# A change to a kernel

A Trainium2 kernel in raw Bass. Each change is traced through the code before it is run; then its result is given, and at the end why.

## The inputs

From the reference program:

~~~python
D_MODEL = 1024
BATCH = 1
SEQ = 1024
DEPTH = 1
CHUNK = 64
MAX_STREAM_CHUNKS = 64
POOL_WINDOWS = (2, 4, 8, 16)
POOL_GROUPS = len(POOL_WINDOWS)
D_POOL = D_MODEL // 2
POOL_GW = D_POOL // POOL_GROUPS
D_CONV = D_MODEL // 2
CONV_WIDTH = 31
N_HEADS = 8
QK_NOPE = 64
QK_ROPE = 32
V_HEAD = 64
Q_LORA = 384
KV_LORA = 256
ROPE_THETA = 10000.0
Q_BLOCK = 128
N_BRANCH = 3
OFF_CONV = D_POOL
OFF_Q = OFF_CONV + 2 * D_CONV
OFF_KV = OFF_Q + Q_LORA
OFF_KR = OFF_KV + KV_LORA
OFF_GATE = OFF_KR + QK_ROPE
D_IN = OFF_GATE + N_BRANCH * D_MODEL
IN_SPLITS = (OFF_CONV, OFF_Q, OFF_KV, OFF_KR, OFF_GATE)
N_EXPERTS = 16
N_GROUPS = 4
EXPERTS_PER_GROUP = N_EXPERTS // N_GROUPS
TOPK_GROUPS = 1
TOP_K = 2
D_EXPERT = 512
MOE_BLOCK = 128
D_PLE = 256
DEEPNORM_ALPHA = (2 * DEPTH) ** 0.25
DEEPNORM_BETA = (8 * DEPTH) ** -0.25
LN_EPS = 1e-5
RMS_EPS = 1e-6
CTX_LEN = 256
GRID_W = 64
ATTN_HEADS = 4
ATTN_HEAD_DIM = 64
ATTN_V_DIM = 2 * ATTN_HEAD_DIM
ATTN_V_W = ATTN_HEADS * ATTN_V_DIM
def setup_inputs(seed=0):
    out = dict(first_inputs(seed))
    for name, value in second_inputs(seed + 1).items():
        if name != "x":
            out[name + "_2"] = value
    return out
def setup_inputs(seed=0):
    import zlib
    import numpy as np
    out = dict(_drawn_inputs(seed))
    spreads = {}
    factors = {'conv_ln_b': 2.713,
     'q_norm_g': 3.519,
     'kv_norm_g': 3.328,
     'norm_post_ffn_2': 4.045,
     'lambda_q2_2': 5.23,
     'lambda_k2_2': 3.92,
     'subln_g_2': 2.773}
    for name, (base, spread) in spreads.items():
        noise = np.random.default_rng([zlib.crc32(name.encode()), seed]).standard_normal(out[name].shape)
        drawn = base * np.exp(spread * noise) if base else spread * noise
        out[name] = jnp.asarray(drawn.astype(out[name].dtype))
    for name, factor in factors.items():
        out[name] = (out[name] * factor).astype(out[name].dtype)
    return out
~~~

## The kernel

This version passes the check below. Parts that the changes do not touch are left out, as marked.

~~~python
from contextlib import ExitStack
import numpy as np
import concourse.bass as bass
from concourse import mybir
F32 = mybir.dt.float32
I32 = mybir.dt.int32
F32R = mybir.dt.float32r
ALU = mybir.AluOpType
ACT = mybir.ActivationFunctionType
AX = mybir.AxisListType.X
P = 128
S = 1024
# ... lines 13 to 18 left out
SA = S + CTX
NH1, NOPE, ROPE, VH = 8, 64, 32, 64
QD = NOPE + ROPE
# ... lines 22 to 25 left out
NE, NG, EPG = 16, 4, 4
# ... lines 27 to 40 left out
    at = 0
# ... lines 42 to 55 left out
BASE = 2560
UPPER = BASE + 20672
class Chain:
    def __init__(self, eng, sem, start=0):
        self.eng, self.sem, self.start, self.n = eng, sem, start, 0
# ... lines 61 to 65 left out
    def step(self, ins):
        self.did(ins)
        self.wait()
class Core:
    def __init__(self, nc, ctx, ins, out):
        self.nc, self.ins, self.out = nc, ins, out
# ... lines 72 to 75 left out
        self.arena = ctx.enter_context(nc.sbuf_tensor("arena", [P, UPPER], F32))
        self.ps = ctx.enter_context(nc.psum_tensor("banks", [P, 8, HALF], F32))
    def open_upper(self, ctx, name, dt=F32, first=UPPER, end=ARENA):
        self.regions[first] = end, ctx.enter_context(self.nc.sbuf_tensor(name, [P, end - first], dt))
    def place(self, at, *shape, parts=P, dt=None):
        n = int(np.prod(shape))
        first, end, tensor = 0, UPPER, self.arena
        for x in self.regions:
            if first < x <= at:
                first, (end, tensor) = x, self.regions[x]
        assert at + n <= end, (at, shape)
        v = tensor[0:parts, at - first:at - first + n]
        if dt is not None:
            v = v.bitcast(dt)
        if len(shape) == 2:
            v = v.rearrange("p (a b) -> p a b", a=shape[0])
        elif len(shape) == 3:
            v = v.rearrange("p (a b c) -> p a b c", a=shape[0], b=shape[1])
        return v
    def col(self, name, a=0, b=None):
        at, n = COLS[name]
        return self.arena[:, at + a:at + (n if b is None else b)]
    def semaphore(self, name):
        sem = self.nc.alloc_semaphore(name)
# ... lines 100 to 152 left out
    for out, turn in ((sin_arg, 0.0), (cos_arg, 0.25)):
        chain.step(v.tensor_scalar(out, ang, float(1 / two_pi), turn, ALU.mult, ALU.add))
        chain.step(v.tensor_scalar(out, out, magic, magic, ALU.add, ALU.subtract))
    for out, turn, tmp in ((sin_arg, 0.0, pos_i.bitcast(F32)), (cos_arg, 0.25, pos_i.bitcast(F32))):
# ... lines 157 to 161 left out
def norm_and_modulation(core, x_at, xhat_dram, hT, at, mod_dram, trig_dram):
    nc, ps = core.nc, core.ps
    sem = lambda n: core.semaphore("n1_" + n)
# ... lines 165 to 177 left out
    row = core.place(at, HALF)
    bias = core.place(at + HALF, HALF)
# ... lines 180 to 185 left out
    with nc.Block() as block:
# ... lines 187 to 247 left out
        def _(a):
# ... lines 249 to 254 left out
            for b in range(2):
# ... lines 256 to 258 left out
                for k in range(ND):
                    n = ND * b + k
                    a.wait_ge(turned, n + 1)
                    a.activation(hT[:, k, b * HALF:(b + 1) * HALF], ps[:, n % 6, :], ACT.Identity,
                                 bias=core.col("ln_in_b", k, k + 1),
                                 scale=core.col("ln_in_g", k, k + 1)).then_inc(taken, 1)
# ... lines 265 to 272 left out
    def __init__(self, v, core, m, tapped, made=None):
        self.v, self.core, self.z, self.acc, self.tapped = v, core, m["z"], m["acc"], tapped
# ... lines 275 to 277 left out
        v, core, k = self.v, self.core, self.made[ch]
# ... lines 279 to 290 left out
        for _ in range(n):
# ... lines 292 to 299 left out
        for _ in range(SLOT):
# ... lines 301 to 303 left out
def first_projections(core, m):
    nc, ps, hT, u, z, acc, lat = core.nc, core.ps, m["hT"], m["u"], m["z"], m["acc"], m["lat"]
    sem = lambda n: core.semaphore("in_" + n)
    loaded, high_made, low_made, taken = ([sem(f"{n}{i}") for i in range(2)] for n in (
        "w", "high", "low", "taken"))
    done, cleared, h_high, h_low = map(sem, ("done", "cleared", "h_high", "h_low"))
# ... lines 310 to 312 left out
    at = m["split"]
# ... lines 314 to 318 left out
    with nc.Block() as block:
# ... lines 320 to 332 left out
        def _(pe):
# ... lines 334 to 337 left out
            for j in range(2):
                pe.wait_ge(low_made[j], 1)
                for k in range(ND):
                    pe.wait_ge(h_low, k + 1)
# ... lines 342 to 353 left out
        def _(a):
            def high(k):
                a.activation(rounded(hh[:, k, :]), hT[:, k, :], ACT.Copy).then_inc(h_high, 1)
            def split(i, j):
# ... lines 358 to 360 left out
                a.activation(rounded(fl(wh[j])), fl(w[j]), ACT.Copy).then_inc(high_made[j], 1)
# ... lines 362 to 392 left out
        def _(v):
            def low(k):
                v.wait_ge(h_high, k + 1)
                v.tensor_tensor(rounded(hl[:, k, :]), hT[:, k, :], plain(hh[:, k, :]),
                                ALU.subtract).then_inc(h_low, 1)
# ... lines 398 to 445 left out
def heads_and_branches(core, m):
    nc, ps, lat, u, acc, vt = core.nc, core.ps, m["lat"], m["u"], m["acc"], m["vt"]
    sem = lambda n: core.semaphore("hb_" + n)
# ... lines 449 to 451 left out
    (uq_loaded, ukv_loaded, pw_loaded, trig_loaded, rows_stored, squared, geared, summed, rooted, inverted, scaled,
     made, turned, levels, pooled, mixed, added, centred, squared_c, var_summed, var_rooted, var_inverted, normed,
     shaped, pool_steps) = map(sem, (
# ... lines 455 to 457 left out
    at = m["free"]
# ... lines 459 to 471 left out
    col = lambda t, c: t[:, c * HALF:(c + 1) * HALF]
# ... lines 473 to 481 left out
    with nc.Block() as block:
# ... lines 483 to 520 left out
        def _(pe):
# ... lines 522 to 530 left out
            def sums(b, tiles, ready, first):
                for k, rows in enumerate(tiles):
                    pe.wait_ge(ready, first + k + 1)
                    for c in range(2):
                        t = pe.matmul(ps[:, b + c, :], core.col("ones"), col(rows, c), start=(k == 0),
                                      stop=(k == len(tiles) - 1), skip_group_check=True)
                return t
            unit(KSWAP, 1, lambda k, c: core.col("swap")[0:ROPE, 0:ROPE],
                 lambda k, c: col(lat[0:ROPE, 5, :], c), ROPE)
            sums(0, sq[0:3], squared, 0).then_inc(summed, 1)
            sums(2, sq[3:5], squared, 3).then_inc(summed, 1)
# ... lines 542 to 558 left out
            sums(2, sqc, squared_c, 0).then_inc(var_summed, 1)
# ... lines 560 to 572 left out
        def _(a):
            def evict(n):
# ... lines 575 to 579 left out
                if n == KSWAP:
                    t = a.activation(halves(ksw), src[0:ROPE], ACT.Copy)
                elif n < UV:
                    t = a.activation(halves(dest[n]), src, ACT.Copy)
                elif n < POOLED:
                    t = a.activation(vt[:, 2 * (n - UV):2 * (n - UV) + 2, :], src, ACT.Copy)
                else:
                    g = n - POOLED
                    t = a.activation(halves(u[:, g, PADU:]), src, ACT.Copy, scale=core.col("pool_scale", g, g + 1))
                t.then_inc(out["act"], 1)
            def root(dst, b, n, eps, done):
                a.activation(halves(dst), ps[:, b:b + 2, :], ACT.Sqrt, bias=core.col(eps),
                             scale=1.0 / n).then_inc(done, 1)
            for k in range(5):
                a.activation(sq[k], lat[:, k, :], ACT.Square).then_inc(squared, 1)
            for x, n in enumerate((3 * P, 2 * P)):
                a.wait_ge(summed, x + 1)
# ... lines 597 to 608 left out
            for k in range(4):
                a.wait_ge(normed, k + 1)
                a.activation(acc[:, k, :], acc[:, k, :], ACT.Silu, bias=core.col("conv_ln_b", k, k + 1),
                             scale=core.col("conv_ln_g", k, k + 1)).then_inc(shaped, 1)
# ... lines 613 to 616 left out
        def _(v):
# ... lines 618 to 629 left out
            def invert(x, ready, count, done):
                v.wait_ge(ready, count)
                v.reciprocal(rs[x], rs[x]).then_inc(done, 1)
# ... lines 633 to 661 left out
            for k in range(4):
                v.wait_ge(centred, k + 1)
                v.tensor_tensor(acc[:, k, :], acc[:, k, :], rs[0], ALU.mult).then_inc(normed, 1)
        @block.gpsimd
        def _(g):
            c = Chain(g, pool_steps)
            def rope(raw, sw, rows):
                c.did(g.tensor_tensor(raw, raw, cos_t[0:rows], ALU.mult))
                c.step(g.tensor_tensor(sw, sw, sin_t[0:rows], ALU.mult))
# ... lines 671 to 683 left out
                                core.col("pool_inv", 16 * grp, 16 * grp + 16), ALU.mult).then_inc(pooled, 1)
            g.wait_ge(trig_loaded, 16 * 16)
            wait_evicted(g, KSWAP)
            rope(lat[0:ROPE, 5, :], ksw, ROPE)
            for x in range(2):
                wait_evicted(g, QSWAP + x)
                rope(qraw[x], qsw[x], P)
def latent_attention(core, m):
    nc, ps, vt, oT = core.nc, core.ps, m["vt"], m["oT"]
# ... lines 693 to 703 stand in the diff
    scale = float(QD) ** -0.5
    N = 2 * NT
    G = N * NH1 // 2
    where = lambda g: (g // N, g % N // 2, g % 2)
    with nc.Block() as block:
        @block.sync
        def _(sp):
            for t in range(NT):
                sp.dma_start(vt[:, t, :], m["v1"][t]).then_inc(v_loaded[t], 16)
            sp.wait_ge(h_low, ND)
            for it in range(1, NH1 // 2):
                if it >= 2:
                    sp.wait_ge(scored, N * (it - 1))
# ... lines 717 to 721 left out
        def _(g):
            for x in range(ND):
                g.tensor_copy(rounded(hh[:, x, :]), hT[:, x, :]).then_inc(h_high, 1)
                g.wait_ge(h_high, x + 1)
                g.tensor_tensor(rounded(hl[:, x, :]), hT[:, x, :], plain(hh[:, x, :]),
                                ALU.subtract).then_inc(h_low, 1)
        @block.tensor
        def _(pe):
            def scores(g):
                it, i, j = where(g)
                x = it % 2
                if i == 0:
                    pe.wait_ge(q_loaded[x][j], 64 * (it // 2 + 1))
                if g >= 2:
                    pe.wait_ge(exped, g - 1)
                keys = (i + 1) * P
                for c in range(0, keys, HALF):
                    wd = min(HALF, keys - c)
                    t = pe.matmul(ps[:, 2 * j + c // HALF, 0:wd], m["q1"][x][j][:, i * P:(i + 1) * P],
                                  m["k1"][x][j][:, c:c + wd], start=True, stop=True)
# ... lines 742 to 775 stand in the diff
            def bias(g):
                _, i, j = where(g)
                v.wait_ge(scored, g + 1)
                row = flat2(ps, 2 * j)
# ... lines 780 to 815 stand in the diff
                if g >= 2:
# ... lines 817 to 827 stand in the diff
    sem = lambda n: core.semaphore("mg_" + n)
    p_loaded, stored = ([sem(f"{n}{i}") for i in range(2)] for n in ("p", "stored"))
    g_loaded = m["wg_loaded"]
    high_made, low_made, gates_made, gated, made, used, ready, steps = map(sem, (
        "high", "low", "gates_made", "gated", "made", "used", "ready", "steps"))
    GW, PW, NU, NB = GATE_W, 12 * P + 4, 6, 3
    piece = lambda t, b: t[:, b * ND * P:(b + 1) * ND * P]
    hh, hl = m["hh"], m["hl"]
    at = m["split"]
    wh, wl = core.place(at, GW), core.place(at + GW, GW)
    at = m["free"]
# ... lines 839 to 845 left out
    with nc.Block() as block:
# ... lines 847 to 896 left out
        def _(a):
            def split(it, j):
                a.wait_ge(g_loaded[j], it * 16 + 16)
                for b in range(NB):
                    a.activation(rounded(piece(wh, b)), piece(wg[j], b), ACT.Copy).then_inc(high_made, 1)
            split(0, 0)
            def turn(it, j, nxt):
                n0 = it * (2 * NU) + j * NU
                a.wait_ge(p_loaded[j], it * 16 + 16)
                for n in range(NU):
                    b = n % 3
                    a.wait_ge(gates_made, n0 + n + 1)
                    a.wait_ge(used, n0 + n + 9)
                    a.activation(sg[(n + j * NU) % NSG], ps[:, n, :], ACT.Sigmoid,
                                 bias=wp[j][:, 12 * P + b:12 * P + b + 1]).then_inc(gated, 1)
                if nxt:
                    split(*nxt)
            with a.Fori(0, last) as it:
                turn(it, 0, (it, 1))
                turn(it, 1, (it + 1, 0))
            turn(last, 0, (last, 1))
            turn(last, 1, None)
        @block.vector
        def _(v):
# ... lines 921 to 927 left out
            def turn(ch, it, j, nxt):
                n0 = it * (2 * NU) + j * NU
                v.wait_ge(stored[j], it * 16)
                for n in range(NU):
                    c, b = n // 3, n % 3
                    if nxt and n == NU - NSG:
                        split(*nxt)
                    v.wait_ge(gated, n0 + n + 1)
                    v.wait_ge(made, n0 + n + 1)
                    ch.wait()
                    v.wait_ge(ready, it * 4 + 2 * j + c)
                    v.tensor_tensor(part[min(b, 1)], sg[(n + j * NU) % NSG], ps[:, 6 + n % 2, :],
                                    ALU.mult).then_inc(used, 1)
                    if b:
                        v.wait_ge(used, n0 + n + 13)
                    if b == 1:
                        ch.did(v.tensor_tensor(part[0], part[0], part[1], ALU.add))
                    elif b == 2:
                        v.tensor_tensor(out[j][:, c * HALF:(c + 1) * HALF], part[0], part[1],
                                        ALU.add).then_inc(ready, 1)
            with v.Fori(0, last) as it:
                ch = Chain(v, steps, it * 4)
                turn(ch, it, 0, (it, 1))
                turn(ch, it, 1, (it + 1, 0))
# ... lines 952 to 962 left out
def output_and_norm(core, m):
    nc, ps = core.nc, core.ps
    sem = lambda n: core.semaphore("og_" + n)
# ... lines 966 to 968 left out
    (weights, made, taken, var_ready, rstd_ready, h_ready, turned, moved, routed, kept, steps, pool_steps,
     ada_loaded, cols_loaded, w_high, w_low, m_high, m_low, scaled) = map(
        sem, ("weights", "made", "taken", "var", "rstd", "h_ready", "turned", "moved", "routed", "kept", "steps",
              "pool_steps", "ada", "cols", "w_high", "w_low", "m_high", "m_low", "scaled"))
    at = m["low"]
# ... lines 974 to 978 left out
    at = m["st_at"]
    st, mv, rstd = core.place(at, 12), core.place(at + 12, 2), core.place(at + 16, 1)
    at = m["split"]
# ... lines 982 to 988 left out
    with nc.Block() as block:
# ... lines 990 to 1035 left out
        def _(pe):
# ... lines 1037 to 1049 left out
            def turn(n):
                pe.wait_ge(h_ready, n + 1)
                if n:
                    pe.wait_ge(moved, n)
                for k in range(ND):
                    t = pe.transpose(ps[:, 2 + k // 4, (k % 4) * P:(k % 4 + 1) * P],
                                     b[f"h{n % 2}"][:, k * P:(k + 1) * P], core.col("ident"))
                t.then_inc(turned, 1)
            def logits(n):
                pe.wait_ge(weights, 16 * 5)
                pe.wait_ge(moved, n + 1)
                if n:
                    pe.wait_ge(kept, n)
# ... lines 1063 to 1075 left out
        def _(a):
            def high_m(n):
# ... lines 1078 to 1081 left out
                a.activation(rounded(fl(mh[j])), b[f"mt{j}"], ACT.Copy).then_inc(m_high, 1)
            high_m(0)
            for k in range(ND):
                a.wait_ge(wo_loaded[k % NW], 16 * (k // NW + 1))
                a.activation(rounded(wh[:, k, :]), raw[k % NW], ACT.Copy).then_inc(w_high, 1)
            high_m(1)
            a.wait_ge(w_low, ND)
            for n in range(NT):
# ... lines 1090 to 1096 left out
                a.activation(b["hT"], flat2(ps, 2), ACT.Copy).then_inc(moved, 1)
# ... lines 1098 to 1100 left out
        def _(v):
# ... lines 1102 to 1126 left out
            def keep(n):
                v.wait_ge(routed, n + 1)
                v.tensor_copy(m["logits"][:, n * NE:(n + 1) * NE], ps[:, 4, 0:NE]).then_inc(kept, 1)
# ... lines 1130 to 1144 left out
def first_best(c, v, out, x, rank, peak, tmp, n):
    shape = list(x.shape)
    spread = lambda t: t.unsqueeze(2).to_broadcast(shape)
# ... lines 1148 to 1152 left out
def route(core, m):
    nc, ps = core.nc, core.ps
    sem = lambda n: core.semaphore("rt_" + n)
    (sig, steps, numbered, picked, counted, marked, listed, b_loaded, act_ready, done, mod_taken,
     mod_stored) = map(sem, ("sig", "steps", "numbered", "picked", "counted", "marked", "listed", "b_loaded",
                             "silu", "done", "mod_taken", "mod_stored"))
    w_loaded = sem("w")
    at = m["free"]
# ... lines 1161 to 1169 left out
    nb, pend, pstart = take(NE), take(NE), take(NE)
# ... lines 1171 to 1173 left out
    place, lane = take(2 * NT), take(P)
    above, in_block, in_row = take(2 * NT, NBLK + 1), take(2 * NT, NBLK), take(2 * NT, P)
    row, bias, both = take(2, HALF), take(2, HALF), take(ND, 2)
# ... lines 1177 to 1182 left out
    with nc.Block() as block:
        @block.vector
        def _(v):
# ... lines 1186 to 1202 left out
            wide = lambda t: t.unsqueeze(2).to_broadcast([P, NT * NG, EPG])
# ... lines 1204 to 1240 left out
            for i in range(2):
                here = slice(i * NT, (i + 1) * NT)
                v.tensor_tensor(in_block[:, here, :], in_block[:, here, :],
                                core.col("token").unsqueeze(2).to_broadcast([P, NT, NBLK]), ALU.mult).then_inc(marked, 1)
# ... lines 1245 to 1304 left out
    nc, ps = core.nc, core.ps
    sem = lambda n: core.semaphore("e1_" + n)
# ... lines 1307 to 1316 left out
    at = m["low"]
# ... lines 1318 to 1326 left out
    at = UPPER
# ... lines 1328 to 1461 left out
            def step(j, more):
                if more:
                    for s in range(NU - 1):
                        split(j + 1, s)
                silu(j)
                if more:
                    move_x(j + 1)
                    split(j + 1, NU - 1)
                move_h(j)
                if not isinstance(j, int) or j:
                    take_y(j - 1)
                for s in range(NU, NS):
                    split(j, s)
# ... lines 1475 to 1500 left out
            def step(j, more):
                if more:
                    for s in range(NU - 1):
                        split(j + 1, s)
                gate(j)
                if more:
                    move_x(j + 1)
                    split(j + 1, NU - 1)
                move_h(j)
                for s in range(NU, NS):
                    split(j, s)
# ... lines 1512 to 1515 left out
def combine_experts(core, m):
    nc, ps, xnT = core.nc, core.ps, m["xnT"]
    sem = lambda n: core.semaphore("ce_" + n)
# ... lines 1519 to 1531 left out
    at = m["free"]
# ... lines 1533 to 1544 left out
    at = early["rest"]
# ... lines 1546 to 1550 left out
    at = UPPER + 2 * D
# ... lines 1552 to 1555 left out
    at = m["split"]
# ... lines 1557 to 1563 left out
    with nc.Block() as block:
# ... lines 1565 to 1676 left out
        def _(pe):
# ... lines 1678 to 1715 left out
            def turn_x(slot, half):
                if slot < NTC:
                    pe.wait_ge(ctx_scaled, slot + 1)
                    rows = x[slot]
                else:
                    pe.wait_ge(scaled, slot - NTC + 1)
                    rows = xr
# ... lines 1723 to 1746 left out
        def _(a):
# ... lines 1748 to 1771 left out
            def scale(n):
# ... lines 1773 to 1776 left out
            def move_x(slot, half):
                a.wait_ge(x_turned, 2 * slot + half + 1)
                first, shift = ((S + slot * P, 2 * ND) if slot < NTC else ((slot - NTC) * P, 0))
                for k in range(4):
                    kk = 4 * half + k
                    t = a.activation(xnT[:, kk, first:first + P], ps[:, 7, k * P:(k + 1) * P], ACT.Identity,
                                     scale=cols[:, shift + ND + kk:shift + ND + kk + 1],
                                     bias=cols[:, shift + kk:shift + kk + 1])
# ... lines 1785 to 1822 left out
def second_projections(core, m):
    nc, ps, xnT = core.nc, core.ps, m["xnT"]
    sem = lambda n: core.semaphore("p2_" + n)
    loaded, taken = ([sem(f"{n}{i}") for i in range(2)] for n in ("w", "taken"))
    (x_high, x_low, high_made, low_made, done, tables, swapped, sined, cosined, added, gated, steps) = map(sem, (
        "x_high", "x_low", "high", "low", "done", "tables", "swapped", "sined", "cosined", "added", "gated", "steps"))
    w = [core.place(m["free"] + i * D, ND, P) for i in range(2)]
    at = m["split"]
# ... lines 1831 to 1841 left out
    turned = [dst for _, dst, _ in units[:NR]]
    pieces = lambda width: [(c, c * HALF, min(HALF, width - c * HALF)) for c in range(-(-width // HALF))]
    spun = flat2(ps, 6)
    with nc.Block() as block:
# ... lines 1846 to 1916 left out
        def _(v):
# ... lines 1918 to 1930 left out
            def mix(n):
                h = (n - MIXED) // 2
                wc = lambda t: core.col("conv2", 3 * h + t, 3 * h + t + 1)
                row = u[:, h, :]
# ... lines 1935 to 1959 left out
def differential_attention(core, m):
    nc, ps = core.nc, core.ps
    q, k, v1, vt = (m[n] for n in ("q", "k", "v", "v2"))
    qa, ql, ka, o = m["qa"], m["ql"], m["ka"], m["o2"]
    sem = lambda n: core.semaphore("da_" + n)
    scored, biased, exped, k_high, k_low, q_high, q_low, q_copied = ([sem(f"{n}{i}") for i in range(2)] for n in (
# ... lines 1966 to 1968 left out
    combined, turned, moved, summed, kept, steps, gained, squared, normed, pool_steps = map(sem, (
        "combined", "turned", "moved", "summed", "kept", "steps", "gained", "squared", "normed", "pool_steps"))
    e, at_ = m["e2"], m["a2"]
    at = m["free_too"]
# ... lines 1973 to 1977 left out
    G = NH2 * NT
    nb, den, inv, ratio = take(4), take(4), take(4), take(4)
# ... lines 1980 to 1984 left out
    rows = [full[:, 3 * i * HALF:3 * i * HALF + SA] for i in range(2)]
    where = lambda g: (g // NT, g % NT)
    here = [slice(0, 64), slice(64, P)]
    with nc.Block() as block:
# ... lines 1989 to 1997 left out
        def _(pe):
# ... lines 1999 to 2027 left out
            def turn(g, r):
                lo, hi = GROUPS[r]
                if r == 0:
                    pe.wait_ge(combined, g + 1)
                    if g:
                        pe.wait_ge(moved, 3 * g)
                elif r == 1:
                    if g:
                        pe.wait_ge(kept, g)
                else:
                    pe.wait_ge(moved, 3 * g + 1)
                for t in range(lo, hi):
                    ins = pe.transpose(ps[:, BANK[r], (t - lo) * P:(t - lo + 1) * P],
                                       e[g % 2][:, 1, t * P:(t + 1) * P], core.col("ident"))
                ins.then_inc(turned, 1)
            def sums(g):
                h, _ = where(g)
                pe.wait_ge(moved, 3 * g + 3)
                for t in range(NK2):
                    own = at_[g % 2][t // 8]
                    ins = pe.matmul(ps[:, 7, 0:P], own[:, t % 8, :], vt[t // 8][:, t % 8, h * P:(h + 1) * P],
                                    start=(t == 0), stop=(t == NK2 - 1), skip_group_check=True)
                ins.then_inc(summed, 1)
# ... lines 2051 to 2073 left out
        def _(v):
# ... lines 2075 to 2083 left out
            def bias(g, i):
# ... lines 2085 to 2122 left out
        def _(a):
# ... lines 2124 to 2127 left out
            def exp(g, i):
# ... lines 2129 to 2135 left out
                a.activation(e[g % 2][:, i, :], rows[i], ACT.Exp, bias=nb[:, x:x + 1],
                             accum_out=den[:, x:x + 1]).then_inc(exped[i], 1)
# ... lines 2138 to 2170 left out
        def _(g):
# ... lines 2172 to 2189 left out
            def norm(n):
                h, i = where(n)
                row, r = o[:, h, i * P:(i + 1) * P], rs[:, n:n + 1]
# ... lines 2193 to 2205 left out
def mix_output(core, m):
    nc, ps = core.nc, core.ps
    sem = lambda n: core.semaphore("mo_" + n)
# ... lines 2209 to 2212 left out
     turned, moved, parted, part_moved, summed, steps, pool_steps, ff_cleared) = map(sem, (
         "zeroed", "staged", "made", "squared", "rooted", "taken", "h_ready",
         "h_squared", "h_rooted", "x_ready", "turned", "moved", "parted", "part_moved", "summed", "steps",
         "pool_steps", "ff_cleared"))
# ... lines 2217 to 2221 left out
    at = m["split"]
# ... lines 2223 to 2232 left out
    at = UPPER
# ... lines 2234 to 2237 left out
    with nc.Block() as block:
        @block.sync
        def _(sp):
            for k in range(4, ND):
                sp.dma_start(wo[k], core.ins["w_out2_k"][:, k, :]).then_inc(wo_loaded[k - 4], 16)
            rows = m["rows"]
# ... lines 2244 to 2292 left out
        def _(pe):
# ... lines 2294 to 2314 left out
            def turn(n):
                pe.wait_ge(x_ready, n + 1)
                if n:
                    pe.wait_ge(moved, n)
                for k in range(ND):
                    x = pe.transpose(ps[:, 4 + k // 4, (k % 4) * P:(k % 4 + 1) * P],
                                     xn[n % 2][:, k * P:(k + 1) * P], core.col("ident"))
                x.then_inc(turned, 1)
# ... lines 2323 to 2403 left out
        def _(v):
# ... lines 2405 to 2416 left out
            c.did(v.tensor_tensor(g1, g1, m["rows"][4], ALU.mult))
            c.did(v.scalar_tensor_tensor(sc2, sc2, 1.0, m["rows"][5], ALU.add, ALU.mult))
            c.step(v.tensor_tensor(m["rows"][3], m["rows"][3], m["rows"][6], ALU.mult))
            def step(n):
                j = n % 2
                if n:
                    v.wait_ge(x_ready, n)
                v.wait_ge(rooted, n + 1)
                v.scalar_tensor_tensor(t, flat2(ps, 2 * j), rs, g1, ALU.mult, ALU.mult).then_inc(taken, 1)
                v.wait_ge(taken, n + 1)
                v.wait_ge(h_loaded[j], 16 * (n // 2 + 1))
                if n >= 2:
                    v.wait_ge(h_stored[j], 16 * (n // 2))
                v.tensor_tensor(h[j], t, hin[j], ALU.add).then_inc(h_ready, 1)
                v.wait_ge(h_rooted, n + 1)
                v.wait_ge(h_ready, n + 1)
                v.scalar_tensor_tensor(t, h[j], hr, sc2, ALU.mult, ALU.mult).then_inc(steps, 1)
                v.wait_ge(steps, n + 1)
                if n >= 2:
                    v.wait_ge(x_stored[j], 16 * (n // 2))
                    v.wait_ge(turned, n - 1)
                v.tensor_tensor(xn[j], t, sh2, ALU.add).then_inc(x_ready, 1)
                if n + 2 < NT:
                    low_o(n + 2)
            for n in range(NT):
                step(n)
            v.wait_ge(summed, NT)
            v.tensor_copy(m["logits2"], ps[:, 0, 0:P]).then_inc(row_steps, 1)
RAW, RING = 8, 4
def expert_choice(core, m):
    nc, ps = core.nc, core.ps
    sem = lambda n: core.semaphore("ec_" + n)
    centred, exped, ready, turned, steps, chosen, back, kept, flipped = map(sem, (
        "centred", "exped", "ready", "turned", "steps", "chosen", "back", "kept", "flipped"))
    at = m["free"]
# ... lines 2452 to 2462 left out
    spread = peak.unsqueeze(2).to_broadcast([P, NT, NE])
    with nc.Block() as block:
# ... lines 2465 to 2469 left out
        def _(v):
# ... lines 2471 to 2473 left out
            v.tensor_tensor(aff, lg, spread, ALU.subtract).then_inc(centred, 1)
            v.wait_ge(exped, 1)
            c.step(v.tensor_reduce(peak, aff, AX, ALU.add))
            c.step(v.reciprocal(peak, peak))
            for x in range(2):
                here = slice(x * HT, (x + 1) * HT)
                v.tensor_tensor(halves[:, :, x, :], aff[:, here, :], spread[:, here, :], ALU.mult).then_inc(ready, 1)
            v.wait_ge(turned, 1)
            c.step(v.tensor_copy(affT, ps[0:NP, 0, :]))
            for r in range(CAP // 8):
                best, where = val[:, 8 * r:8 * r + 8], idx[:, 8 * r:8 * r + 8]
# ... lines 2485 to 2489 left out
            v.tensor_copy(best2, ps[:, 2, 0:NP]).then_inc(kept, 1)
            v.tensor_copy(where2, ps[:, 3, 0:NP]).then_inc(kept, 1)
            v.wait_ge(flipped, 1)
            v.wait_ge(kept, 2)
# ... lines 2494 to 2500 left out
        def _(a):
            a.wait_ge(centred, 1)
            a.activation(fl, fl, ACT.Exp).then_inc(exped, 1)
        @block.tensor
        def _(pe):
# ... lines 2506 to 2512 left out
            pe.transpose(ps[:, 3, 0:NP], idf, core.col("ident")[0:NP, 0:NP]).then_inc(back, 1)
            pe.wait_ge(kept, 2)
            pe.matmul(ps[:, 4, 0:NE], core.col("flip"), best2[:, NE:NP], start=True, stop=True)
            pe.matmul(ps[:, 5, 0:NE], core.col("flip"), where2[:, NE:NP], start=True, stop=True).then_inc(flipped, 1)
def chosen_experts(core, m):
    nc, ps = core.nc, core.ps
    sem = lambda n: core.semaphore("e2_" + n)
    raw, loaded = m["ring"], m["ring_loaded"]
    (high_made, low_made, used, gathered, x_turned, x_high, x_low, silu_done, h_ready,
     h_turned, h_high, h_low, y_ready, added, h_loaded) = map(sem, (
         "high", "low", "used", "gathered", "x_turned", "x_high", "x_low", "silu_done",
         "h_ready", "h_turned", "h_high", "h_low", "y_ready", "added", "h_loaded"))
    at = m["free"]
# ... lines 2526 to 2531 left out
    at = m["split"]
# ... lines 2533 to 2542 left out
    with nc.Block() as block:
# ... lines 2544 to 2578 left out
        def _(pe):
            def turn_x(e):
                pe.wait_ge(gathered, e * 16 + 16)
                if e >= 2:
                    pe.wait_ge(h_low, e - 1)
# ... lines 2584 to 2607 left out
            def down(e):
                pe.wait_ge(h_low, e + 1)
# ... lines 2610 to 2631 left out
        def _(a):
            def split(kind, e, ks):
                for k in ks:
# ... lines 2635 to 2638 left out
                    a.activation(rounded(high[n % RING]), raw[n % RAW], ACT.Copy).then_inc(high_made, 1)
            def move_x(e):
                a.wait_ge(x_turned, e + 1)
                a.activation(rounded(fl(xT[0])), flat2(ps, 4), ACT.Copy).then_inc(x_high, 1)
# ... lines 2643 to 2647 left out
            def move_h(e):
                a.wait_ge(h_turned, e + 1)
                a.activation(rounded(fl(hT[0])), flat2(ps, 4), ACT.Copy).then_inc(h_high, 1)
            def weigh(e):
# ... lines 2652 to 2654 left out
                a.activation(yo, flat2(ps, 6), ACT.Copy, scale=m["ec_weight"][:, e:e + 1]).then_inc(y_ready, 1)
# ... lines 2656 to 2673 left out
        def _(v):
# ... lines 2675 to 2689 left out
            def move_h(e):
                v.wait_ge(h_high, e + 1)
                v.tensor_tensor(rounded(fl(hT[1])), flat2(ps, 4), plain(fl(hT[0])),
                                ALU.subtract).then_inc(h_low, 1)
# ... lines 2694 to 2706 left out
def last_residual(core, m):
    nc = core.nc
    sem = lambda n: core.semaphore("lr_" + n)
    loaded = [sem(f"loaded{i}") for i in range(NT)]
    squared, rooted, ready, stored, pool_steps, scaled = map(sem, (
        "squared", "rooted", "ready", "stored", "pool_steps", "scaled"))
    at = m["free"]
# ... lines 2714 to 2716 left out
    g2, h = m["rows"][3], m["h_last"]
    out = core.out.rearrange("o (i p) d -> (o i) p d", p=P)
    with nc.Block() as block:
# ... lines 2720 to 2728 left out
        def _(a):
            for i in range(NT):
# ... lines 2731 to 2733 left out
                a.activation(sq, ff[i], ACT.Square, accum_out=ss[:, i:i + 1]).then_inc(squared, 1)
# ... lines 2735 to 2748 left out
def build(nc, ins, out):
    with ExitStack() as ctx:
        core = Core(nc, ctx, ins, out)
# ... lines 2752 to 2758 left out
        def at(x):
            return BASE + x
# ... lines 2761 to 2783 left out
        m["oT"] = core.place(at(12352), 4, S)
        run(load_constants)
        with ExitStack() as own:
            core.open_upper(own, "upper_norm")
            run(norm_and_modulation, at(8192), m["xhat"], m["hT"], UPPER, m["mod"], m["trig"])
        lat_end = at(27008)
        kind = ExitStack()
        core.open_upper(kind, "upper_latent", F32, UPPER, lat_end)
        m["lat"] = core.place(UPPER, 6, S)
# ... lines 2793 to 2798 left out
        core.regions = {UPPER: core.regions[UPPER]}
        sets = [UPPER, at(4096)]
# ... lines 2801 to 2803 left out
        with ExitStack() as own:
            core.open_upper(own, "upper_heads", F32, lat_end)
            m["free"] = lat_end
            m["vt"] = core.place(at(45440), NT, HALF)
            run(heads_and_branches, m)
        core.regions = {UPPER: core.regions[UPPER]}
        m["free"] = at(43392)
        core.open_upper(kind, "upper_split_h", F32R, lat_end, m["free"])
        m["hh"], m["hl"] = core.place(lat_end, ND, S), core.place(lat_end + ND * S, ND, S)
        m["wg"] = [core.place(at(0) + i * GATE_W, GATE_W) for i in range(2)]
        m["wg_loaded"] = [core.semaphore(f"gates_w{i}") for i in range(2)]
# ... lines 2815 to 2820 stand in the diff
        core.open_upper(kind, "upper_split_gates", F32R, m["split"])
        run(merge, m)
        kind.close()
        core.regions = {}
        kind = ExitStack()
        ada_end = at(29056)
        core.open_upper(kind, "upper_output", F32, UPPER, ada_end)
        m["low"], m["split"], m["wr_at"], m["st_at"] = at(0), ada_end, at(20480), at(28864)
        m["ada"] = [core.place(x, ND, HALF) for x in (at(12288), at(16384), UPPER, at(24768))]
        with ExitStack() as own:
            core.open_upper(own, "upper_split_out", F32R, ada_end)
            run(output_and_norm, m)
        core.regions = {UPPER: core.regions[UPPER]}
# ... lines 2834 to 2839 left out
        core.regions = {}
# ... lines 2841 to 2858 left out
        with ExitStack() as kind:
            core.open_upper(kind, "upper_combine", F32, UPPER, at(29056))
            core.open_upper(kind, "upper_split_gate", F32R, at(29056))
            run(combine_experts, m)
        core.regions = {}
        middle = at(24960)
        core.open_upper(ctx, "upper_middle", F32, UPPER, middle)
# ... lines 2866 to 2869 left out
        m["gb"] = core.place(UPPER, 4, S)
# ... lines 2871 to 2881 left out
        m["v2"] = [core.place(UPPER, 8, HALF), core.place(at(18432), 2, HALF)]
# ... lines 2883 to 2890 left out
        m["wo2_loaded"], m["wo2_rest"], m["rows_loaded"] = map(core.semaphore, (
# ... lines 2892 to 2899 left out
        m["rows"] = [core.place(at(x), D) for x in (13312, 14336, 15360, 11264, 16384, 17408, 18432)]
# ... lines 2901 to 2905 left out
        m["ring"] = [core.place(x, 2 * D) for x in (at(12288), at(14336), at(16384), at(18432),
                                                    UPPER, UPPER + 2 * D, at(6144), at(8192))]
# ... lines 2908 to 2922 left out
def constants(f):
    part = np.arange(P)
    c = {name: np.zeros((P, n), np.float32) for name, (_, n) in COLS.items()}
    c["ident"][:] = np.eye(P)
    c["flip"][:] = np.eye(P)[::-1]
# ... lines 2928 to 2932 left out
    c["turn"][other, part] = np.where(part % 32 < 16, -1, 1)
    c["sin_sign"][:, 0] = np.where(part % 32 < 16, -1, 1)
# ... lines 2935 to 2959 left out
def by_k_wide(w):
    wide = np.zeros((w.shape[0], 32), np.float32)
# ... lines 2962 to 2965 left out
def kernel(**inputs):
# ... lines 2967 to 2970 left out
    at = {"pool": 0, "a": 512, "gate": 1024, "cq": 1536, "ckv": 1920, "kr": 2176, "gates": 2208}
# ... lines 2972 to 2988 left out
    row = (axis // 64).astype(np.float32)[:, None] * inv
# ... lines 2990 to 3023 left out
    ins = {k: nc.dram_tensor("in_" + k, v.shape, I32 if v.dtype == np.int32 else F32,
                             kind="ExternalInput").ap() for k, v in arrays.items()}
# ... lines 3026 to 3029 left out
~~~

## The check

Each version is built for the chip and then run in the instruction-level simulator with its race detector on. The run must end, and the outputs must be finite and agree with the reference within bounds. A version can fail by a data race, a semaphore race, a deadlock, NaN or inf, wrong values, a read of memory that it has not written, or a refusal by the build. The simulator fills memory that was never written with NaN and refuses most reads of bytes that still belong to an earlier tile. The race detector takes semaphore waits and drains, with what follows from them, as order. Queue order serves between TensorE's matmuls and transposes, except in the row-tile case below; on another engine it does not order a compute instruction's write after an earlier compute instruction's read, whatever the distance. It also counts as data races, when nothing orders them, two engines on one PSUM bank and 32-partition quadrant, reads included; two matmuls from different row tiles of one tiling mode into one bank and quadrant; and two Pool instructions in which different Q7 cores both read or both write the same 16 partitions, the cores being counted from each operand's start partition. A wait on an engine's compute instruction covers its earlier compute instructions. Most reads of SBUF or PSUM bytes last written under another tensor's name are refused, padding included.

## Change 1, to the kernel above

~~~diff
--- before.py
+++ after.py
@@ -693,11 +693,13 @@
     sem = lambda n: core.semaphore("at_" + n)
     q_loaded = m["q_loaded"]
     v_loaded = [sem(f"v{t}") for t in range(NT)]
-    scored, biased, exped, normed, turned, moved, summed, kept, steps, h_high, h_low = map(sem, (
-        "scored", "biased", "exped", "normed", "turned", "moved", "summed", "kept", "steps", "h_high", "h_low"))
+    scored, biased, exped, spread, flipped, flat, turned, moved, summed, kept, steps, h_high, h_low = map(sem, (
+        "scored", "biased", "exped", "spread", "flipped", "flat", "turned", "moved", "summed", "kept", "steps",
+        "h_high", "h_low"))
     at = UPPER + 4 * S
     e = [core.place(at + i * S, S) for i in range(2)]
     tiny = core.place(at + 2 * S, 16)
+    wide, rows = m["wide"], m["root_rows"]
     pt = [core.place(m["free"] + i * S, NT, P) for i in range(2)]
     hT, hh, hl = m["hT"], m["hh"], m["hl"]
     mx, nb, den, rec = (tiny[:, 4 * i:4 * i + 4] for i in range(4))
@@ -742,34 +744,43 @@
                 t.then_inc(scored, 1)
             def turn(g):
                 _, i, j = where(g)
-                pe.wait_ge(normed, g + 1)
+                pe.wait_ge(exped, g + 1)
                 if g:
                     pe.wait_ge(moved, g)
                 for t in range(i + 1):
                     ins = pe.transpose(ps[:, 4 + t // 4, (t % 4) * P:(t % 4 + 1) * P],
                                        e[j][:, t * P:(t + 1) * P], core.col("ident"))
                 ins.then_inc(turned, 1)
+            def flip(x):
+                pe.wait_ge(spread, x + 1)
+                if x:
+                    pe.wait_ge(flat, x)
+                pe.matmul(ps[:, 7, 0:P], wide[:, x % 2, :], core.col("ident"), start=True, stop=True)\
+                  .then_inc(flipped, 1)
             def sums(x):
                 it, i, _ = where(2 * x)
                 pe.wait_ge(moved, 2 * x + 2)
-                if x >= 2:
-                    pe.wait_ge(kept, x - 1)
+                if x:
+                    pe.wait_ge(kept, x)
                 if it == 0:
                     pe.wait_ge(v_loaded[i], 16)
                 for t in range(i + 1):
                     for j in range(2):
                         h = 2 * it + j
-                        ins = pe.matmul(ps[64 * j:64 * j + 64, 6 + x % 2, 0:P], vt[:, t, h * VH:(h + 1) * VH],
+                        ins = pe.matmul(ps[64 * j:64 * j + 64, 6, 0:P], vt[:, t, h * VH:(h + 1) * VH],
                                         pt[j][:, t, :], start=(t == 0), stop=(t == i), skip_group_check=True)
                 ins.then_inc(summed, 1)
             scores(0)
             scores(1)
             for g in range(G):
-                turn(g)
                 if g + 2 < G:
                     scores(g + 2)
-                if g % 2:
-                    sums(g // 2)
+                turn(g)
+                if g % 2 == 0 and g:
+                    flip(g // 2 - 1)
+                    sums(g // 2 - 1)
+            flip(G // 2 - 1)
+            sums(G // 2 - 1)
         @block.vector
         def _(v):
             c = Chain(v, steps)
@@ -780,36 +791,43 @@
                 c.step(v.memset(row[0:64, i * P + 64:(i + 1) * P], -BIG))
                 c.step(v.reduce_max(mx[:, j:j + 1], row[:, 0:(i + 1) * P], AX))
                 v.tensor_scalar(nb[:, j:j + 1], mx[:, j:j + 1], -scale, None, ALU.mult).then_inc(biased, 1)
-            def normalise(g):
-                _, i, j = where(g)
-                v.wait_ge(exped, g + 1)
-                c.step(v.reciprocal(rec[:, j:j + 1], den[:, j:j + 1]))
-                row = e[j][:, 0:(i + 1) * P]
-                v.tensor_scalar(row, row, rec[:, j:j + 1], None, ALU.mult).then_inc(normed, 1)
+            def widen(x):
+                here = rec[:, 2 * (x % 2):2 * (x % 2) + 2]
+                v.wait_ge(exped, 2 * x + 2)
+                if x >= 2:
+                    v.wait_ge(flipped, x - 1)
+                c.step(v.reciprocal(here, den[:, 2 * (x % 2):2 * (x % 2) + 2]))
+                v.tensor_copy(wide[:, x % 2, :].rearrange("p (j d) -> p j d", j=2),
+                              here.unsqueeze(2).to_broadcast([P, 2, 64])).then_inc(spread, 1)
             def keep(x):
                 it, i, _ = where(2 * x)
                 v.wait_ge(summed, x + 1)
-                v.tensor_copy(oT[:, it, i * P:(i + 1) * P], ps[:, 6 + x % 2, 0:P]).then_inc(kept, 1)
+                v.wait_ge(flat, x + 1)
+                v.tensor_tensor(oT[:, it, i * P:(i + 1) * P], ps[:, 6, 0:P], rows[:, x % 2, :],
+                                ALU.mult).then_inc(kept, 1)
             bias(0)
             bias(1)
-            normalise(0)
             for g in range(G):
-                if g + 1 < G:
-                    normalise(g + 1)
                 if g + 2 < G:
                     bias(g + 2)
                 if g % 2 == 0 and g:
+                    widen(g // 2 - 1)
+                if g % 2 == 1 and g >= 3:
                     keep(g // 2 - 1)
+            widen(G // 2 - 1)
             keep(G // 2 - 1)
         @block.scalar
         def _(a):
             def exp(g):
                 _, i, j = where(g)
+                x = 2 * (g // 2 % 2) + j
                 a.wait_ge(biased, g + 1)
                 if g >= 2:
                     a.wait_ge(turned, g - 1)
+                if g >= 4:
+                    a.wait_ge(spread, g // 2 - 1)
                 a.activation(e[j][:, 0:(i + 1) * P], flat2(ps, 2 * j)[:, 0:(i + 1) * P], ACT.Exp,
-                             bias=nb[:, j:j + 1], scale=scale, accum_out=den[:, j:j + 1]).then_inc(exped, 1)
+                             bias=nb[:, j:j + 1], scale=scale, accum_out=den[:, x:x + 1]).then_inc(exped, 1)
             def move(g):
                 _, i, j = where(g)
                 a.wait_ge(turned, g + 1)
@@ -817,11 +835,19 @@
                     a.wait_ge(summed, g // 2)
                 a.activation(pt[j].rearrange("p a b -> p (a b)")[:, 0:(i + 1) * P], flat2(ps, 4)[:, 0:(i + 1) * P],
                              ACT.Copy).then_inc(moved, 1)
+            def lay(x):
+                a.wait_ge(flipped, x + 1)
+                if x >= 2:
+                    a.wait_ge(kept, x - 1)
+                a.activation(rows[:, x % 2, :], ps[:, 7, 0:P], ACT.Copy).then_inc(flat, 1)
             exp(0)
             for g in range(G):
                 if g + 1 < G:
                     exp(g + 1)
+                if g % 2 == 0 and g:
+                    lay(g // 2 - 1)
                 move(g)
+            lay(G // 2 - 1)
 def merge(core, m):
     nc, ps = core.nc, core.ps
     branch = (m["poolT"], m["acc"], m["oT"])
@@ -2815,6 +2841,8 @@
         with ExitStack() as own:
             core.open_upper(own, "upper_attention", F32, m["free"])
             m["vt"] = core.place(at(45440), NT, HALF)
+            m["wide"] = core.place(at(3072), 2, P)
+            m["root_rows"] = core.place(at(3072 + 2 * P), 2, P)
             run(latent_attention, m)
         del core.regions[m["free"]]
         m["hT_at"], m["free"], m["split"] = at(0), UPPER, m["free"]
~~~

### Trace

**Step 1. The hunks in order.**
- Names: `normed` goes. `spread`, `flipped` and `flat` come. `wide` and `rows` are taken from `m["wide"]` and `m["root_rows"]`.
- TensorE: `turn` waits on `exped`. A new `flip` multiplies `wide` by `ident` into bank 7. `sums` uses bank 6 only and waits `kept` ≥ x. The loop is reordered.
- VectorE: `normalise` is replaced by `widen`, which writes `rec` and `wide`. `keep` multiplies bank 6 by `rows`.
- ScalarE: `exp` puts its sums into one of four `den` columns and waits on `spread`. A new `lay` copies bank 7 to `rows`.
- `build`: `wide` at `at(3072)`, 256 words; `root_rows` at `at(3328)`, 256 words, so the pair ends at `at(3584)`.

**Step 2. Is the deferred division right?**
The sum puts head j on output partitions 64j to 64j+63, with queries on the columns. `wide[q, 64j+d]` is the reciprocal for query q and head j. The matmul `wide.T @ ident` gives `[64j+d, q]`, which is that layout. Multiplying in `keep` scales each output column by its own query's reciprocal, so the algebra holds. `keep` takes one input from PSUM and one from SBUF, which respects the one-PSUM-input limit in the Trainium skill's PSUM page.

**Step 3. Can the new waits deadlock?**
- First trips: PE runs `scores(0)`, `scores(1)`. At g=0 `scores(2)` waits `exped` 1, which `exp(0)` supplies; `turn(0)` needs the same value. At g=1 `scores(3)` needs `exped` 2 from `exp(1)`, and `turn(1)` needs `moved` 1.
- At g=2 `scores(4)` waits `exped` 3. `exp(2)` runs in ACT trip 1 and needs `turned` 1 and `biased` 3, both available. `turn(2)` needs `moved` 2. `flip(0)` needs `spread` 1, which Vector gives at g=2 after `bias(4)`; that needs `scored` 5, already issued. ACT then does `exp(3)`, `lay(0)`, `move(2)`. `move(2)` waits `summed` 1, and `sums(0)` needs only `moved` 2.
- At g=3 Vector does `bias(5)`, fed by `scores(5)`, then `keep(0)`, needing `summed` 1 and `flat` 1. At g=4 `sums(1)` needs `kept` 1, which is met. `exp(4)` needs `spread` 1, which is met.
- Middle trips repeat this. With NT=8 and NH1=8, N=16 and G=64. At the end `flip(31)` needs `spread` 32 from the final `widen(31)`, `sums(31)` needs `kept` 31 from trip g=63, and the last `lay` and `keep` follow.

No cycle appears.

**Step 4. Are the small buffers and banks ordered?**
- Bank 7: `flip(x)` waits `flat` x, so the earlier `lay` has read it.
- Bank 6: `sums(x)` waits `kept` x, so the earlier `keep` has read it.
- `wide` has two halves. `widen(x)` waits `flipped` x-1, so `flip(x-2)` has read the half being rewritten. That flip waited on `spread` x-1, which also covers the earlier copy's read of `rec`.
- `rows` has two halves. `lay(x)` waits `kept` x-1, so `keep(x-2)` has read it.
- `den` has four columns. `exp(g)` waits `spread` g//2-1, which covers `widen(g//2-2)`, the previous user of that column.
- `e[j]`: `exp(g)` waits `turned` g-1, and only the transpose now reads `e`.

Among the new names themselves the ordering is complete.

**Step 5. What lived at `at(3072)` to `at(3584)` before?**
`wide` and `root_rows` lie below `UPPER`, which is `at(20672)`, so `place` puts them in `arena`. The line that places `hT` is left out, so its position has to come from printed lines.

`hT` holds ND×S = 8×1024 = 8192 words. It is written in `norm_and_modulation` and still read in `latent_attention`, after the upper tensor of the norm stage is closed. It must therefore be in the arena. `oT` takes `at(12352)` to `at(16448)`, and only 4224 words remain above it, too few for `hT`. The norm stage also uses `at(8192)` as its `x_at` while it writes `hT`. The only 8192-word span left between `BASE` and that is `at(0)` to `at(8192)`.

The sync queue agrees: `sp.wait_ge(h_low, ND)` stands before the loop of later head loads, and `sets = [UPPER, at(4096)]` puts the second set inside that span. The wait protects `hT` from those loads.

Thus `hT[:, 3, :]` is `at(3072)` to `at(4096)`, and both new buffers lie wholly inside it. The address sits between the end of the first gate buffer and the start of the second head set, which is free only once `hT` is dead.

**Step 6. Is `hT` dead when `widen(0)` writes?**
Pool runs in the same block:
`g.tensor_copy(rounded(hh[:, x, :]), hT[:, x, :])` and then `g.tensor_tensor(rounded(hl[:, x, :]), hT[:, x, :], ...)`, for x from 0 to 7. For x=3 both read the bytes in question; the second finishes at `h_low` 4.

`widen(0)` on Vector waits only `exped` 2. Going back: `exp(1)` waits `biased` 2, `bias(1)` waits `scored` 2, and `scores(1)` waits `q_loaded[0][1]` ≥ 64. That is set 0, at `UPPER`. Its load is not one of those behind the sync queue's `h_low` wait, since that loop begins at `it = 1`. Vector's own body in this function is fully printed and never waits on `h_low` or `h_high`.

The first path from `h_low` to Vector is `q_loaded[1]` at g=16, through `scores(16)`, `bias(16)` and trip g=14. So `widen(0)` to `widen(5)` write `wide` with nothing ordering them after Pool's x=3 reads. `lay(0)` on ScalarE likewise writes `rows` into the same `hT` slice with no such path.

Could `flipped` or `spread` carry it? Both come from PE and Vector alone. The question ends in a real conflict: a Vector write and a Pool read of the same arena bytes, unordered. If Pool is late, it would split reciprocals in place of hidden values, and the merge's gates would also be wrong.

**Step 7. Remaining place: the gate loads.**
Gate buffer 0 spans `at(0)` to `at(3072)`, given three pieces of ND×P = 1024, so it ends where `wide` begins. Buffer 1 overlaps `wide`, but its load line is left out, so no finding rests on it.

**Step 8. Weighing.**
The softmax algebra and wait chain hold up. The fault met first is the unordered overwrite of `hT[:, 3, :]` by `widen(0)`, and then by `lay(0)`. It is missing order on every schedule, while wrong values depend on timing. The placement of `hT` is deduced rather than printed, though three printed lines agree on it. The forecast is a data race report.

Verdict before the run: it fails with a data race (chance of passing: 6 in 100).

### Result

The version failed with a data race.

~~~text
RaceCondition: Single-core race (core 0)
READ(arena) without proper synchronization with prior op WRITE(arena) which is DVE instruction #253, but this READ is only synchronized with DVE instructions through #236.
Prior Instruction I-2711 : DVE TensorCopy wait:S[at_steps]>=11 out=[dt.float32@arena_set+5632:[[23232, 128], [1, 128]]] in=[dt.float32@upper_latent_set+6156:[[6336, 128], [1, 2], [0, 64]]]  update:S[at_spread]++1
Current Instruction I-1624 :  PL TensorCopy out=[dt.float32r@upper_split_h_set+3072:[[16384, 128], [1, 1024]]] in=[dt.float32@arena_set+5632:[[23232, 128], [1, 1024]]]  update:S[at_h_high]++1
~~~

## Trying a fix

Steps 5 and 6 found this fault. Pool's `tensor_copy` I-1624 reads 1024 words at arena offset 5632, `hT[:, 3, :]`, unordered with Vector's 128-word `wide` write I-2711, the message's #253. The first `widen` must wait for `h_low` 4; `lay` then inherits that order through `spread` and `flipped`.

~~~diff
--- before.py
+++ after.py
@@ -794,4 +794,6 @@
             def widen(x):
                 here = rec[:, 2 * (x % 2):2 * (x % 2) + 2]
+                if x == 0:
+                    v.wait_ge(h_low, 4)
                 v.wait_ge(exped, 2 * x + 2)
                 if x >= 2:
~~~

Pool's fourth `h_low` increment follows both of its reads of the slice, so every later write of `wide` or `rows` is ordered after them. Pool waits only on its own `h_high` here, so no cycle arises. The remaining risk is a left-out load of gate buffer 1, which overlaps both buffers: if it starts inside this block with no wait for their last readers, a second race shows. That load likely belongs to the merge, since the second head set overlaps it too. Chance of passing: 80 in 100.

The patched version passed the check.

The run confirms that the wait orders the reported read before the write; the patched version was not run on a chip. The patch cures the fault at the count needed. With it, Vector's first `widen`, and what follows it, waits for Pool's x = 3 pair. The wait could stand just before the `tensor_copy`, past the reciprocal. "overlaps both buffers" rests on `GATE_W`, which is left out, and the place of that load was a guess.

## Why change 1 failed

The rule is the message's: a write and another engine's read of the same bytes need an order between them that follows from waits or drains, and `widen(0)`'s wait on `exped` 2 says nothing of Pool's reads of `hT[:, 3, :]`. Before the change Vector wrote nothing into `hT` in this block, and the later head loads were held by `sp.wait_ge(h_low, ND)`. A chip could be harmed, if Pool runs late: the Trainium skill's architecture overview calls unsynchronised access to the same memory a real hazard (not run).

The trace in hindsight. Step 5 decided it, by placing `hT` at `at(0)`; step 6 found the unordered Pool read. The result confirms both.

Step 3 is false at "`sums(0)` needs only `moved` 2": with `it == 0` it also waits `v_loaded[i]` at 16, which the sync queue's opening loads supply, so its no-cycle finding stands.

The end of gate buffer 0 in steps 5 and 7 rests on `GATE_W`, whose value is left out. The limit at `widen(5)` in step 6 rests on left-out loads of `q_loaded[1]`. The unordered write by `lay(0)` to the same slice follows from the printed waits but was not named by the message. The patched version leaves both buffers in place and orders that write too, through `spread` and `flipped`.

To carry over. When a change places a new buffer at a fixed offset in a shared arena, work out which tensor covers those words and whether another engine or a DMA may still read or write them, then look for a chain of waits from that access to the new writer.
